# A change to a kernel

A Trainium2 kernel in raw Bass. Each change is traced through the code before it is run; then its result is given, and at the end why.

## The inputs

From the reference program:

~~~python
D_MODEL = 1024
BATCH = 1
SEQ = 512
DEPTH = 2
CHUNK = 64
Q_BLOCK = 128
EPS = 1e-6
SSD_HEAD_DIM = 64
SSD_WIDTH = D_MODEL // 2
SSD_HEADS = SSD_WIDTH // SSD_HEAD_DIM
SSD_GROUPS = 2
SSD_STATE = 64
CONV_WIDTH = 4
XBC_WIDTH = SSD_WIDTH + 2 * SSD_GROUPS * SSD_STATE
POOL_WINDOWS = (2, 4, 8, 16)
POOL_GROUPS = len(POOL_WINDOWS)
POOL_WIDTH = D_MODEL // 4
POOL_GROUP_DIM = POOL_WIDTH // POOL_GROUPS
SB_HEAD_DIM = 64
SB_WIDTH = D_MODEL // 4
SB_HEADS = SB_WIDTH // SB_HEAD_DIM
MIX_WIDTH = SSD_WIDTH + POOL_WIDTH + SB_WIDTH
IN_WIDTH = SSD_WIDTH + XBC_WIDTH + SSD_HEADS + POOL_WIDTH + 3 * SB_WIDTH
PEER_HEADS = 8
PEER_TOPK = 16
N_KEYS = 128
N_EXPERTS = N_KEYS * N_KEYS
PEER_QDIM = 256
PEER_HALF = PEER_QDIM // 2
PEER_BLOCK = 128
kernel_name = "hybrid_ssd_pool_stickbreak_peer"
_drawn_inputs = setup_inputs
def setup_inputs(seed: int = 0):
    key = jax.random.key(seed)
    ks = jax.random.split(key, 22)
    L, D = DEPTH, D_MODEL
    f32 = jnp.float32
    nrm = jax.random.normal
    dt0 = jnp.exp(jax.random.uniform(ks[9], (L, SSD_HEADS), f32,
                                     float(np.log(1e-3)), float(np.log(1e-1))))
    return {
        'x': nrm(ks[0], (BATCH, SEQ, D), f32),
        'c': nrm(ks[1], (BATCH, D), f32),
        'ada_w': nrm(ks[2], (L, D, 6 * D), f32) * (0.5 * D ** -0.5),
        'ada_b': nrm(ks[3], (L, 6 * D), f32) * 0.01,
        'mix_norm_g': 1.0 + 0.05 * nrm(ks[4], (L, D), f32),
        'ffn_norm_g': 1.0 + 0.05 * nrm(ks[5], (L, D), f32),
        'w_in': nrm(ks[6], (L, D, IN_WIDTH), f32) * D ** -0.5,
        'conv_w': nrm(ks[7], (L, CONV_WIDTH, XBC_WIDTH), f32) * CONV_WIDTH ** -0.5,
        'conv_b': nrm(ks[8], (L, XBC_WIDTH), f32) * 0.01,
        'dt_bias': dt0 + jnp.log(-jnp.expm1(-dt0)),
        'a_log': jnp.log(jax.random.uniform(ks[10], (L, SSD_HEADS), f32, 1.0, 16.0)),
        'd_skip': 1.0 + 0.05 * nrm(ks[11], (L, SSD_HEADS), f32),
        'ssd_norm_g': 1.0 + 0.05 * nrm(ks[12], (L, SSD_WIDTH), f32),
        'pool_w': nrm(ks[13], (L, POOL_GROUPS, POOL_GROUP_DIM, POOL_GROUP_DIM), f32) * POOL_GROUP_DIM ** -0.5,
        'pool_scale': 1.0 + 0.1 * nrm(ks[14], (L, POOL_WIDTH), f32),
        'w_out': nrm(ks[15], (L, MIX_WIDTH, D), f32) * MIX_WIDTH ** -0.5,
        'peer_wq': nrm(ks[16], (L, D, PEER_HEADS * PEER_QDIM), f32) * D ** -0.5,
        'peer_keys': nrm(ks[17], (L, PEER_HEADS, 2, N_KEYS, PEER_HALF), f32) * PEER_HALF ** -0.5,
        'peer_u': nrm(ks[18], (L, N_EXPERTS, D), f32) * D ** -0.5,
        'peer_v': nrm(ks[19], (L, N_EXPERTS, D), f32),
        'final_norm_g': 1.0 + 0.05 * nrm(ks[20], (D,), f32),
    }
def setup_inputs(seed=0):
    import zlib
    import numpy as np
    out = dict(_drawn_inputs(seed))
    spreads = {}
    factors = {'conv_b': 3.489}
    for name, (base, spread) in spreads.items():
        noise = np.random.default_rng([zlib.crc32(name.encode()), seed]).standard_normal(out[name].shape)
        drawn = base * np.exp(spread * noise) if base else spread * noise
        out[name] = jnp.asarray(drawn.astype(out[name].dtype))
    for name, factor in factors.items():
        out[name] = (out[name] * factor).astype(out[name].dtype)
    return out
~~~

## The kernel

This version passes the check below. Parts that the changes do not touch are left out, as marked.

~~~python
from contextlib import ExitStack
import concourse.bass as bass
from concourse import mybir
F32 = mybir.dt.float32
F32R = mybir.dt.float32r
U32 = mybir.dt.uint32
ALU = mybir.AluOpType
ACT = mybir.ActivationFunctionType
AX = mybir.AxisListType
P = 128
LAYERS = 2
D = 1024
KT = D // P
T = 512
NT = T // P
# ... lines 16 to 21 left out
N_IN = 18
# ... lines 23 to 34 left out
PAD = 16
PJW = PAD + T
ADA_SETS = 3
ADA_COLS = 2 * D
ADA_GROUPS = ADA_COLS // T
ADA_SLOTS = 3
ADA_CHUNKS = ADA_SETS * KT
ADA_BANK = ((7, 7, 7), (5, 6, 7))
FIRST_ADA = (0, 2, 1, 4, 3, 6, 5, 7)
# ... lines 44 to 65 left out
GATE_LOOP = 8
OH_SLOTS = 4
POOL_LO0 = U0 + 2
GATHER0 = 37
POOL_LO1 = U0 + GATHER0 + 2
def quads_of(n):
    if not GATE0 <= n < GATE1:
        return []
    i = n - GATE0
    first = i // 2 * 3 + i % 2
    return [q for q in ([first] if i % 2 == 0 else [first, first + 1]) if q < QUADS]
assert [q for n in range(N_KEYS) for q in quads_of(n)] == list(range(QUADS))
STORES = 4
STORE_KEYS = N_KEYS // STORES
def stores_of(n):
    return [(c, part) for c in range(GSTORED) for part in range(STORES)
            if (c + 1) * CHUNK_QUADS - 1 in quads_of(n - part)]
assert sum(len(stores_of(n)) for n in range(N_KEYS)) == GSTORED * STORES
RING = 5
UG = HK + EXTRA
# ... lines 86 to 94 stand in the diff
assert sum(U_GATHERS) == UG and U_GATHERS[N_KEYS - 1] == 0, sum(U_GATHERS)
V_GATHERS = [0] + [2 if _b % 7 == 2 else 1 for _b in range(1, N_KEYS - 1)] + [0]
# ... lines 97 to 101 left out
_c = 0
for _n, _w in PARAMS:
# ... lines 104 to 112 stand in the diff
ATT_OUT = (0, 1, 2, 5)
RHS_PARTS = 2 * KT + 1
# ... lines 115 to 118 left out
    def __init__(self, eng, sem, settled=None):
        self.eng, self.sem, self.settled, self.n = eng, sem, settled, 0
# ... lines 121 to 130 left out
def build(nc, xT, cT, final_g, adaw, wst, params, keysT, u_0, u_1, v_0, v_1, g_dram, a_dram, outT):
    u_rows, v_rows = (u_0, u_1), (v_0, v_1)
    ctx = ExitStack()
    with ctx:
        def sb(name, shape, dt=F32, where=ctx):
            return where.enter_context(nc.sbuf_tensor(name, shape, dt))
        def sem(name):
            return ctx.enter_context(nc.semaphore(name))
        ident = sb("ident", [P, P])
# ... lines 140 to 142 left out
        ones = sb("ones", [P, P])
        iota = sb("iota", [P, P])
        inv_count = sb("inv_count", [P, 2, PAD])
        htok2 = sb("htok2", [P, D])
# ... lines 147 to 156 left out
        vacc = sb("vacc", [P, D], where=over_h)
        vacc2 = sb("vacc2", [P, D], where=over_h)
# ... lines 159 to 161 left out
        w_raw = sb("w_raw", [P, RAWS, D])
# ... lines 163 to 165 left out
        ssd_g = tiny[:, 0, 16:20]
        eps_x = tiny[:, 0, 20:21]
# ... lines 168 to 173 stand in the diff
                return first_ada[:, n - 3, :]
            if n < KT:
                rows = Z0 if n == 6 else Q0
                return pj[:, rows:rows + 4, :].rearrange("p a t -> p (a t)")[:, 0:ADA_COLS]
            if n % 2 == 0:
                return nrm[:, :, :].rearrange("p a t -> p (a t)")
            if n < 2 * KT:
                return pj[:, Q0:Q0 + 4, :].rearrange("p a t -> p (a t)")[:, 0:ADA_COLS]
            return h32[:, 0:4, :].rearrange("p a t -> p (a t)")
# ... lines 183 to 191 left out
        pj = sb("pj", [P, N_IN, PJW], where=mixer)
        h32 = sb("h32", [P, KT, T], where=mixer)
        nrm = sb("nrm", [P, 4, T], where=mixer)
        start = ExitStack()
        first_ada = sb("first_ada", [P, 3, ADA_COLS], where=start)
# ... lines 197 to 203 left out
        y_tok = sb("y_tok", [P, NT, T], where=scan)
# ... lines 205 to 221 left out
        raw_rows = pj[:, 0:Z0, :].rearrange("p a t -> p (a t)")
        arg.append(raw_rows[:, 0:WA])
        zs += [raw_rows[:, WA:2 * WA], raw_rows[:, 2 * WA:3 * WA]]
        nlk.append(pj[:, Z0:Z0 + 4, :].rearrange("p a t -> p (a t)")[:, 0:WA])
        mixer.close()
        mixed = h32
# ... lines 228 to 239 left out
        ring = sb("ring", [P, RING, D], where=router)
        htok = sb("htok", [P, D], where=router)
# ... lines 242 to 273 left out
        late = ExitStack()
        sb("late_pad", [P, 22912], where=late)
        ada_buf = sb("ada_buf", [P, ADA_SLOTS, ADA_COLS], where=late)
        sb("to_rows", [P, 29728 - 29056], where=late)
        ada_row = [sb(f"ada_row{s}", [P, T], where=late) for s in range(2)]
        late.close()
        def row_place(n):
            return h32[:, 5 + n, :] if n in (1, 2) else ada_row[n % 2][:, :]
# ... lines 282 to 286 left out
        bank = [ctx.enter_context(nc.psum_tensor(f"bank{i}", [P, T], F32)) for i in range(8)]
# ... lines 288 to 292 left out
        s_gate = sem("layer_may_start")
        s_par = sem("params_in")
# ... lines 295 to 300 stand in the diff
        s_modr = sem("next_modulation_taken")
        s_mod = sem("mod_ready")
        s_raw = [sem(f"w_raw_in{s}") for s in range(RAWS)]
        s_wh = sem("w_hi_ready")
        s_wl = sem("w_lo_ready")
# ... lines 306 to 313 stand in the diff
        s_rows = sem("root_rows_done")
        s_x = sem("x_updated")
# ... lines 316 to 356 left out
        s_yroot = sem("y_root_ready")
        s_ynroot = sem("y_newton_root_ready")
        s_yrows = sem("y_root_rows_done")
# ... lines 360 to 407 left out
        s_out = sem("out_sum_done")
        s_fin = sem("result_ready")
        s_ret = sem("result_stored")
# ... lines 411 to 418 stand in the diff
            sp.dma_start(cond[:, :], cT).then_inc(s_cin, 16)
            for h in range(2):
                half = slice(h * KT // 2, (h + 1) * KT // 2)
# ... lines 422 to 452 left out
            for l in range(LAYERS):
# ... lines 454 to 482 left out
        def _(pool):
            for k in (0, 2, 4, 6):
                pool.dma_start(ada_place(k), adaw[0, k]).then_inc(s_ada0[k], 16)
            pool.memset(ones[:, :], 1.0).then_inc(s_const, 1)
            pool.memset(ident[:, :], 0.0).then_inc(s_const, 1)
# ... lines 488 to 495 left out
            pool.affine_select(out=ident[:, :], in_=ident[:, :], compare_op=ALU.not_equal, fill=1.0,
# ... lines 497 to 503 left out
            def load_ada(l, c):
                n = l * ADA_CHUNKS + c
                if n == KT:
# ... lines 507 to 513 stand in the diff
                pool.dma_start(ada_place(n), adaw[l, c]).then_inc(ada_sem(n)[0], 16)
            for c in range(KT, ADA_CHUNKS):
# ... lines 516 to 523 left out
            def gather(l, k):
# ... lines 525 to 529 left out
                rows = u_rows[l] if k < UG else v_rows[l]
                pool.indirect_dma_start(
                    out=ring[:, n % RING, :], out_offset=None, in_=rows[:, :],
                    in_offset=bass.IndirectOffsetOnAxis(ap=gidx[:, k % UG:k % UG + 1], axis=0)
                ).then_inc(s_g[n % RING], 16)
            for l in range(LAYERS):
                if l == 0:
                    pool.wait_ge(s_rhs, KT + 1)
                    for c in range(ADA_CHUNKS):
# ... lines 539 to 552 left out
        def _(act):
            steps = Steps(act, s_act)
            def hi(l, n):
                g = l * STREAM + n
                if g == LAYERS * STREAM:
# ... lines 558 to 560 left out
                    act.wait_ge(s_tile, g - 1)
                nc.scalar.activation(w_hi[g % 2][:, :, :].rearrange("p a b -> p (a b)"), w_raw[:, g % RAWS, :],
# ... lines 563 to 577 stand in the diff
                for k in range(KT):
                    act.wait_ge(s_nrm, l * 2 * KT + (which * KT + k + 1))
                    nc.scalar.activation(hH[:, k, :], h32[:, k, :], ACT.Identity,
                                         bias=mod[:, 3 * which, k:k + 1]).then_inc(s_hh, 1)
            def ada_rows(at, i):
# ... lines 583 to 586 left out
                nc.scalar.activation(row_place(n), bank[ADA_BANK[at][i]][:, :], ACT.Copy).then_inc(s_arow, 1)
            act.wait_ge(s_cin, 16)
            nc.scalar.activation(tiny[:, 0, 0:KT], cond[:, :], ACT.Silu).then_inc(s_cond, 1)
            for l in range(LAYERS):
                root_table()
                for k in range(KT):
                    if l > 0:
                        act.wait_ge(s_x, (l - 1) * KT + k + 1)
                    elif k % (KT // 2) == 0:
                        act.wait_ge(s_in[k // (KT // 2)], 16)
# ... lines 597 to 603 stand in the diff
                if l == 0:
                    hi(0, 0)
# ... lines 606 to 615 left out
                def att_exps(h):
# ... lines 617 to 622 left out
                    nc.scalar.activation(ez[h % 2][:, :], ez[h % 2][:, :], ACT.Exp, scale=-1.0).then_inc(s_ez, 1)
                def att_logs(h):
                    act.wait_ge(s_ez, l * 4 + h + 1)
                    nc.scalar.activation(ez[h % 2][:, :], ez[h % 2][:, :], ACT.Ln, bias=ones[:, 0:1]).then_inc(s_lg, 1)
                def tile_copy(n):
                    nc.scalar.activation(pj[:, n, PAD:PJW], bank[n % 2][:, :], ACT.Copy).then_inc(s_taken, 1)
                for n in range(N_IN - 1):
# ... lines 630 to 640 left out
                    if n == 2:
                        act.wait_ge(s_dtg, l + 1)
                        nc.scalar.activation(dt_part, bank[4][:, :], ACT.Copy).then_inc(s_dtp, 1)
# ... lines 644 to 651 left out
                    if n == Z0 + 4:
                        act.wait_ge(s_taken, l * TAKEN + Z0 + 4 + 2)
                        nc.scalar.activation(pj[:, Z0:Z0 + 4, PAD:PJW], pj[:, Z0:Z0 + 4, PAD:PJW], ACT.Silu).then_inc(s_zsi, 1)
# ... lines 655 to 661 left out
                nc.scalar.activation(y_tok[:, :, :], xbc[:, 0:4, :], ACT.Square).then_inc(s_ysq, 1)
# ... lines 663 to 667 left out
                nc.scalar.activation(hH[:, 4:6, :], mixed[:, 4:6, :], ACT.Copy).then_inc(s_hh, 1)
                def att_weights(h):
# ... lines 670 to 676 stand in the diff
                nc.scalar.activation(hH[:, 0:4, :], mixed[:, 0:4, :], ACT.Copy).then_inc(s_hh, 1)
                att_exps(2)
# ... lines 679 to 684 left out
                nc.scalar.activation(hH[:, 6, :], mixed[:, 6, :], ACT.Copy).then_inc(s_hh, 1)
# ... lines 686 to 692 left out
                nc.scalar.activation(hH[:, 7, :], mixed[:, 7, :], ACT.Copy).then_inc(s_hh, 1)
# ... lines 694 to 699 left out
                    if k == 3:
                        hi(l, WQ0)
# ... lines 702 to 708 stand in the diff
                    s = n % 2
                    hi(l, WQ0 + n + 2)
                    act.wait_ge(s_sc, l * N_Q + n + 1)
                    nc.scalar.activation(qT[:, s, :], bank[s][:, :], ACT.Copy).then_inc(s_taken, 1)
# ... lines 713 to 718 left out
                for n in range(N_KEYS):
                    for q in quads_of(n):
                        act.wait_ge(s_oh, l * QUADS + q + 1)
                        for t in range(QUAD):
                            oh = oneh[q % OH_SLOTS][:, 1, t, :]
                            ins = nc.scalar.activation(oh, oh, ACT.Copy, scale=idxT[:, 2, q * QUAD + t:q * QUAD + t + 1])
# ... lines 725 to 730 left out
                    if n == 1:
                        act.wait_ge(s_htr, l + 1)
                        for h in range(2):
                            nc.scalar.activation(htok[:, h * T:(h + 1) * T], bank[6 + h][:, :], ACT.Copy).then_inc(s_htv, 1)
                    if n == 2 * PICK_TILES + 1:
                        act.wait_ge(s_htr2, l + 1)
# ... lines 737 to 743 stand in the diff
                        act.wait_ge(s_rtt, l * (NT - 1) + tt - 1)
                        t0 = EXTRA if tt == 2 else 0
                        nc.scalar.activation(idxT[:, :, (tt - 2) * P - EXTRA + t0:(tt - 1) * P - EXTRA],
                                             bank[2][:, 0:3 * P].rearrange("p (a b) -> p a b", a=3)[:, :, t0:P],
                                             ACT.Copy).then_inc(s_idx, 1)
                    for q in quads_of(n):
# ... lines 750 to 754 left out
                        nc.scalar.activation(
                            home[:, :, i * QUAD:(i + 1) * QUAD].rearrange("p e t -> p t e"),
                            bank[2 + q % 2][:, :].rearrange("p (t e) -> p t e", t=QUAD),
                            ACT.Copy).then_inc(s_gv, 1)
                    for c, part in stores_of(n):
                        e = slice(part * STORE_KEYS, (part + 1) * STORE_KEYS)
# ... lines 761 to 763 left out
                    if n >= N_KEYS - 2:
                        b = n - (N_KEYS - 2)
                        act.wait_ge(s_cp, l * N_KEYS + b + 1)
                        nc.scalar.activation(c_hi[:, b, :], coef[:, b, :], ACT.Copy).then_inc(s_chi, 1)
                act.wait_ge(s_gd, l * GATHERS + UG)
                nc.scalar.activation(gcoef[:, :], gact[:, :], ACT.Gelu).then_inc(s_ga, 1)
                for b in range(N_KEYS):
                    if b + 2 < N_KEYS:
                        act.wait_ge(s_cp, l * N_KEYS + b + 3)
                        nc.scalar.activation(c_hi[:, (b + 2) % GROUP, :], coef[:, b % 2, :], ACT.Copy).then_inc(s_chi, 1)
                    if b < N_KEYS - 1:
                        hi(l, EV0 + b + 2)
            root_table()
# ... lines 777 to 783 stand in the diff
            mm = nc.tensor.matmul
            steps = Steps(pe, None, s_pset)
            def project(l, n, s, tokens=None):
                t = slice(0, T) if tokens is None else tokens
# ... lines 788 to 790 left out
                for k in range(KT):
                    for a, b in ((w_hi, hH), (w_hi, hL), (w_lo, hH)):
                        last = mm(bank[s][:, 0:t.stop - t.start], a[s][:, k, :], b[:, k, t],
# ... lines 794 to 796 left out
            def project_pair(l, n, rhs):
# ... lines 798 to 800 left out
                for k in range(KT):
                    pe.wait_ge(s_rhs, rhs + k + 1)
                    for s in range(2):
                        for a, b in ((w_hi, hH), (w_hi, hL), (w_lo, hH)):
                            last = mm(bank[s][:, :], a[s][:, k, :], b[:, k, :],
                                      start=(k == 0 and a is w_hi and b is hH),
                                      stop=(k == KT - 1 and a is w_lo))
# ... lines 808 to 838 stand in the diff
            pe.sem_inc(s_gv, 2)
            pe.wait_ge(s_cond, 1)
            for l in range(LAYERS):
                def ada_chunk(at, c):
                    n = at * ADA_CHUNKS + c
                    i, k = c // KT, c % KT
                    if at == 0 and i >= 1 and k == 0:
                        pe.wait_ge(s_arow, i)
                    first, final = 0, KT - 1
                    if n < KT:
                        first, final = FIRST_ADA[0], FIRST_ADA[-1]
                    pe.wait_ge(*ada_sem(n))
                    for j in range(ADA_GROUPS):
                        last = mm(bank[ADA_BANK[at][i]][32 * j:32 * j + 32, :],
                                  tiny[:, 0, k:k + 1].broadcast_to([P, 32]),
                                  ada_place(n)[:, j * T:(j + 1) * T], start=(k == first), stop=(k == final))
                    last.then_inc(s_adat, 1)
                def modulation(at, i, b):
# ... lines 857 to 859 left out
                    for m in range(T // P):
                        ins = mm(out[:, m, :], row_place(n)[:, m * P:(m + 1) * P], ident[:, 0:P:P // ADA_GROUPS], start=True, stop=True)
                    ins.then_inc(s_adam, 1)
                if l == 0:
                    for c in FIRST_ADA[0:3]:
# ... lines 865 to 874 stand in the diff
                norm_rows(2 * l)
# ... lines 876 to 878 left out
                if l == 0:
                    ada_chunk(0, KT)
                dta = tiny[:, 7, :].rearrange("p (t h) -> p t h", t=NT)
                def dt_groups():
                    pe.wait_ge(s_h32, l + 1)
                    w_dt = PCOL["w_dt"][0]
                    for k in range(KT):
                        last = mm(bank[4][32 * (k % 4):32 * (k % 4) + 32, :],
                                  par[:, w_dt + k * HEADS:w_dt + k * HEADS + 32], h32[:, k, :],
                                  start=(k < 4), stop=(k >= 4))
                    last.then_inc(s_dtg, 1)
                def dt_tokens():
# ... lines 891 to 893 left out
                    for tt in range(NT):
                        last = mm(bank[4][:, tt * HEADS:(tt + 1) * HEADS], dt_part[:, tt * P:(tt + 1) * P], dt_sum,
                                  start=True, stop=True)
                    last.then_inc(s_dtm, 1)
                def decay_sums():
                    pe.wait_ge(s_dta, l + 1)
                    mm(bank[5][:, 64:96], tri_le[:, :], tiny[:, 7, :], start=True, stop=True)
                    mm(bank[5][:, 96:128], ones[:, :], tiny[:, 7, :], start=True, stop=True).then_inc(s_acs, 1)
                def x_tokens(tt):
                    if tt >= 2:
                        pe.wait_ge(s_trv, l * 5 + tt - 1)
                    for j in range(4):
                        last = nc.tensor.transpose(bank[2 + tt % 2][:, j * P:(j + 1) * P],
                                                   xbc[:, j, tt * P:(tt + 1) * P], ident[:, :])
                    last.then_inc(s_tr, 1)
                def b_tokens():
                    pe.wait_ge(s_xbc, l * CONVS + 5)
                    for tt in range(NT):
                        last = nc.tensor.transpose(bank[4][:, tt * P:(tt + 1) * P],
                                                   xbc[:, 4, tt * P:(tt + 1) * P], ident[:, :])
                    last.then_inc(s_tr, 1)
                def c_by_b():
# ... lines 916 to 918 left out
                    for g in range(2):
                        r = slice(64 * g, 64 * g + 64)
                        for tt in range(NT):
                            t = slice(tt * P, (tt + 1) * P)
                            last = mm(bank[5 - 2 * g][:, t], xbc[r, 4, t], xbc[r, 5, t], start=True, stop=True)
                        last.then_inc(s_cb, 1)
                def decay_rows(tt):
                    for g in range(2):
                        if tt >= 1:
                            pe.wait_ge(s_seg, l * 8 + tt * 2 + g - 1)
                        elif g == 0:
                            pe.wait_ge(s_trv, l * 5 + 3)
                        for h in range(4):
                            last = mm(bank[2 if g == 0 else 6][:, h * P:(h + 1) * P],
                                      dta[:, tt, 4 * g + h:4 * g + h + 1].broadcast_to([P, P]), tri_le[:, :],
# ... lines 934 to 1032 left out
                def att_sums(h, rows=range(NT)):
# ... lines 1034 to 1036 left out
                    for i in rows:
                        b, o = ATT_BANK[h % 2][i]
                        for j in range(i, NT):
                            last = mm(bank[b][:, o + (j - i) * P:o + W4[i]], tri_ge[:, :] if j == i else ones[:, :],
                                      nlk[h % 2][:, O4[j]:O4[j] + W4[j]], start=(j == i), stop=(j == NT - 1))
                    if rows[-1] == NT - 1:
                        last.then_inc(s_cum, 1)
                def att_out(h):
                    r = slice(64 * (h % 2), 64 * (h % 2) + 64)
# ... lines 1046 to 1048 left out
                    for i in range(NT):
                        last = mm(bank[ATT_OUT[h]][r, i * P:T], v_tok[:, i, h * HD:(h + 1) * HD],
                                  arg[h % 2][:, O4[i]:O4[i] + W4[i]], start=(i == 0), stop=(i == NT - 1))
                    last.then_inc(s_ay, 1)
                def out_blocks(o, first, ks, t0):
                    for k in range(len(ks)):
                        b = o * len(ks) + k
# ... lines 1056 to 1059 left out
                        for a, r in ((w_hi, hH), (w_hi, hL), (w_lo, hH)):
                            last = mm(bank[o % 2][:, :], a[t % 2][:, c, :], r[:, ks[k], :],
                                      start=(k == 0 and a is w_hi and r is hH),
                                      stop=(k == len(ks) - 1 and a is w_lo))
                        if c == KT - 1:
                            last.then_inc(s_tile, 1)
                        elif k == len(ks) - 1:
# ... lines 1067 to 1081 left out
                for j in range(2):
                    for tt in range(NT):
                        last = nc.tensor.transpose(bank[5 + j][:, tt * P:(tt + 1) * P],
                                                   pj[:, V0 + j, PAD + tt * P:PAD + (tt + 1) * P], ident[:, :])
# ... lines 1086 to 1089 left out
                    modulation(0, 1, 7)
                    modulation(0, 2, 7)
# ... lines 1092 to 1101 stand in the diff
                    pe.wait_ge(s_modt, 1)
# ... lines 1103 to 1113 stand in the diff
                att_scores(3)
# ... lines 1115 to 1128 left out
                out_early(7)
                pe.wait_ge(s_rhs, l * RHS_PARTS + KT + 1)
# ... lines 1131 to 1142 stand in the diff
                    pe.wait_ge(s_taken, l * TAKEN + n + (WQ0 + 3))
                    pe.wait_ge(s_scv, l * N_Q + n + 1)
                    for tt in range(NT):
                        last = mm(bank[2 + s][:, tt * P:(tt + 1) * P], qT[:, s, tt * P:(tt + 1) * P],
# ... lines 1147 to 1149 left out
                for n in range(N_Q - 1):
# ... lines 1151 to 1153 left out
                    if l == 0:
                        for c in chunks_of(n):
                            ada_chunk(1, c)
                        if n == 7:
                            modulation(1, 0, 4)
                def u_tile(n, s):
                    project(l, U0 + n, s, tokens=slice(TG, T))
                def route_rows(tt):
                    pe.wait_ge(s_rt, l * (NT - 1) + tt)
                    for a in range(3):
                        last = nc.tensor.transpose(bank[2][:, a * P:(a + 1) * P], route[:, a, :], ident[:, :])
                    last.then_inc(s_rtt, 1)
# ... lines 1166 to 1174 stand in the diff
                    mm(bank[3][:, 0:3 * HK], spread[0:32, :],
                       route[0:32, :, :].rearrange("p a j -> p (a j)"), start=True, stop=True).then_inc(s_xtr, 1)
# ... lines 1177 to 1185 left out
                for k in range(KT):
                    last = nc.tensor.transpose(bank[6 + k // 4][:, k % 4 * P:(k % 4 + 1) * P], h32[:, k, 0:P], ident[:, :])
# ... lines 1188 to 1203 left out
                per = GATE_LOOP // 2 * 3
                def gate_tiles(i, tiles):
                    for j in range(tiles):
                        u_tile(i * GATE_LOOP + (GATE0 + j), j % 2)
                        for u in quads_of(GATE0 + j):
# ... lines 1209 to 1211 left out
                            for t in range(QUAD):
                                last = mm(bank[2 + u % 2][:, t * P:(t + 1) * P], oneh[u % OH_SLOTS][:, 0, t, :],
                                          oneh[u % OH_SLOTS][:, 1, t, :], start=True, stop=True)
                            last.then_inc(s_gm, 1)
                loops = (GATE1 - GATE0) // GATE_LOOP
                with pe.Fori(0, loops) as i:
                    gate_tiles(i, GATE_LOOP)
                for n in range(GATE0 + loops * GATE_LOOP, GATE1):
                    u_tile(n, n % 2)
                    for u in quads_of(n):
# ... lines 1222 to 1224 left out
                        for t in range(QUAD):
                            last = mm(bank[2 + u % 2][:, t * P:(t + 1) * P], oneh[u % OH_SLOTS][:, 0, t, :],
# ... lines 1227 to 1231 left out
                def v_block(b, j, first=False, final=False):
# ... lines 1233 to 1235 left out
                    for k in (2, 3, 4, 5, 6, 7, 0, 1) if first else range(KT):
                        if first and k < 2:
                            pe.wait_ge(s_taken, l * TAKEN + TAKEN + 1 + k)
                        for w, c in ((w_hi, c_hi), (w_hi, c_lo), (w_lo, c_hi)):
                            last = mm(bank[k][:, TG:T], w[j % 2][:, k, :], c[:, j, :],
                                      start=(first and w is w_hi and c is c_hi), stop=(final and w is w_lo))
                        if final:
                            if k == 0:
                                pe.wait_ge(s_gd, (l + 1) * GATHERS)
                            nc.tensor.transpose(bank[k][:, 0:P], vacc[:, k * P:(k + 1) * P], ident[:, :])
                            last = mm(bank[k][:, P:TG], vacc2[:, k * P:(k + 1) * P], token_of[:, :], start=True, stop=True)
# ... lines 1247 to 1252 left out
                for j in range(GROUP):
                    v_block(j, j, first=(j == 0))
                with pe.Fori(1, GROUPS - 1) as g:
                    for j in range(GROUP):
                        v_block(g * GROUP + j, j)
# ... lines 1258 to 1264 stand in the diff
            steps = Steps(dve, s_dve, s_dset)
            link = steps.link
            v = nc.vector
            def lo(l, n):
                g = l * STREAM + n
                if g == LAYERS * STREAM or g == LAYERS * STREAM + 1:
# ... lines 1271 to 1277 left out
            def inv_root(psum, count, c):
                link(v.scalar_tensor_tensor(nrm[:, 3, c], nrm[:, 2, c], -0.5, nrm[:, 2, c], ALU.mult, ALU.mult))
                link(v.scalar_tensor_tensor(nrm[:, 3, c], psum, count * EPS, nrm[:, 3, c], ALU.add, ALU.mult))
# ... lines 1281 to 1287 stand in the diff
                                           ALU.mult, ALU.mult).then_inc(s_nrm, 1)
                dve.wait_ge(s_rows, 2 * l + which + 1)
                scaled(0)
                scaled(1)
                for k in range(KT):
                    dve.wait_ge(s_hh, l * HI_PARTS + (which * (KT + 4) + k + 1))
                    v.scalar_tensor_tensor(hL[:, k, :], h32[:, k, :], mod[:, 3 * which, k:k + 1],
# ... lines 1295 to 1304 left out
            v.reduce_sum(dt_sum, ident[:, :].rearrange("p (j r) -> p r j", j=4)[:, 0:HEADS, :], AX.X).then_inc(s_const, 1)
            v.reduce_sum(slot_of[:, :], ident[:, :].rearrange("p (s j) -> p s j", s=PH), AX.X)
            v.reduce_sum(token_of[:, :], ident[:, :].rearrange("p (s j) -> p j s", s=PH), AX.X)
            v.memset(eps_x, D * EPS).then_inc(s_const, 1)
            v.memset(eps_y, 2 * P * EPS).then_inc(s_const, 1)
            v.memset(tiny[:, 15, 0:1], 0.0).then_inc(s_gate, 1)
            for l in range(LAYERS):
                dve.wait_ge(s_par, (l + 1) * 16)
                v.memset(pj[:, 0:CONVS, 0:PAD], 0.0)
                v.memset(pj[:, XP0:XP0 + 2, 0:PAD], 0.0)
# ... lines 1315 to 1324 left out
                link(v.tensor_scalar(gs[:, 0, :], gs[:, 0, :], float(D) ** 0.5, None, ALU.mult))
# ... lines 1326 to 1329 left out
                for k in range(KT):
                    ins = v.tensor_scalar(h32[:, k, :], h32[:, k, :], mod[:, 0, k:k + 1], None, ALU.add)
                ins.then_inc(s_h32, 1)
                q = lambda n: tiny[:, n, :]
                def conv(j):
                    dve.wait_ge(s_taken, l * TAKEN + (XS0 + j + 3))
                    src = lambda w: pj[:, XS0 + j, PAD - 3 + w:PJW - 3 + w]
                    link(v.tensor_scalar(xbc[:, j, :], src(0), cw[:, j, 0:1], pcol("conv_b")[:, j:j + 1],
                                         ALU.mult, ALU.add))
                    for w in (1, 2):
                        link(v.scalar_tensor_tensor(xbc[:, j, :], src(w), cw[:, j, w:w + 1], xbc[:, j, :],
                                                    ALU.mult, ALU.add))
                    v.scalar_tensor_tensor(xbc[:, j, :], src(3), cw[:, j, 3:4], xbc[:, j, :],
# ... lines 1343 to 1383 left out
                def cb_masked():
                    for g in range(2):
                        dve.wait_ge(s_cb, l * 2 + g + 1)
                        v.tensor_tensor(cbm[:, g, :, :], bank[5 - 2 * g][:, :].rearrange("p (t c) -> p t c", t=NT),
                                        tri_le[:, :].unsqueeze(1).broadcast_to([P, NT, P]), ALU.mult).then_inc(s_cbv, 1)
# ... lines 1389 to 1405 left out
                def scan_matrix(tt):
# ... lines 1407 to 1410 left out
                    for g in range(2):
                        dve.wait_ge(s_exp, l * 8 + tt * 2 + g + 1)
                        v.tensor_tensor(smat[:, g, :].rearrange("p (h c) -> p h c", h=4),
                                        seg[:, g, :].rearrange("p (h c) -> p h c", h=4),
                                        cbm[:, g, tt, :].unsqueeze(1).broadcast_to([P, 4, P]), ALU.mult).then_inc(s_sm, 1)
                def scan_taken(tt):
# ... lines 1417 to 1430 left out
                    if tt == 0:
                        v.tensor_copy(y_tok[:, tt, :], bank[3][:, :]).then_inc(s_yv, 1)
                    else:
# ... lines 1434 to 1438 left out
                        v.tensor_tensor(y_tok[:, tt, :], y_tok[:, tt, :], bank[3][:, :], ALU.add).then_inc(s_yv, 1)
# ... lines 1440 to 1448 left out
                for n in range(N_IN):
# ... lines 1450 to 1494 left out
                    if n == 10:
                        for p0, j, src in ((0, 0, pool_a), (64, 0, pool_b)):
                            averaged(p0, j, src)
                        link(v.tensor_tensor(pool_c[:, 1, 7:], pool_b[:, 1, 7:], pool_b[:, 1, 3:PJW - 4], ALU.add))
                    if n == 11:
                        link(v.tensor_tensor(pool_a[:, 1, 15:], pool_c[:, 1, 15:], pool_c[:, 1, 7:PJW - 8], ALU.add))
                        for p0, j, src in ((0, 1, pool_c), (64, 1, pool_a)):
                            ins = averaged(p0, j, src)
# ... lines 1503 to 1510 left out
                for j in range(4):
                    v.tensor_tensor(xbc[:, j, :], xbc[:, j, :], pj[:, Z0 + j, PAD:PJW], ALU.mult).then_inc(s_ygv, 1)
# ... lines 1513 to 1540 left out
                def att_taken(h):
                    r = slice(64 * (h % 2), 64 * (h % 2) + 64)
                    dve.wait_ge(s_ay, l * 4 + h + 1)
# ... lines 1544 to 1550 stand in the diff
                        ins = v.scalar_tensor_tensor(mixed[:, j, :], xbc[:, j, :], ssd_g[:, j:j + 1],
                                                     bank[g][:, :], ALU.mult, ALU.mult)
# ... lines 1553 to 1603 left out
                link(v.tensor_scalar(gs[:, 1, :], gs[:, 1, :], float(D) ** 0.5, None, ALU.mult))
# ... lines 1605 to 1639 left out
                v.tensor_copy(htok2[:, :].rearrange("p (k s j) -> p k s j", k=KT, s=PH),
                              h32[:, :, P:TG].unsqueeze(2).broadcast_to([P, KT, PH, EXTRA])).then_inc(s_hsh, 1)
# ... lines 1642 to 1649 left out
                for n in range(N_Q + 1):
                    first = second = 0
                    if n < N_Q - 1:
                        lo(l, WQ0 + n + 3)
                    if n < N_Q:
                        dve.wait_ge(s_sc, l * N_Q + n + 3)
                        steps.settle()
                        first = mark(each(lambda tt: v.max(topv[:, tt, n, 0:8], scored(n, tt))))
                    if n >= 2:
                        dve.wait_ge(s_dve, listed)
                        first = mark(index_rows(n - 2))
# ... lines 1661 to 1664 left out
                    if n < N_Q:
                        dve.wait_ge(s_dve, first)
# ... lines 1667 to 1832 left out
            dve.wait_ge(s_rows, 2 * LAYERS + 1)
# ... lines 1834 to 1894 left out
~~~

## The check

Each version is built for the chip and then run in the instruction-level simulator with its race detector on. The run must end, and the outputs must be finite and agree with the reference within bounds. A version can fail by a data race, a semaphore race, a deadlock, NaN or inf, wrong values, a read of memory that it has not written, or a refusal by the build. The simulator fills memory that was never written with NaN and refuses most reads of bytes that still belong to an earlier tile. The race detector takes semaphore waits and drains, with what follows from them, as order. Queue order serves between TensorE's matmuls and transposes, except in the row-tile case below; on another engine it does not order a compute instruction's write after an earlier compute instruction's read, whatever the distance. It also counts as data races, when nothing orders them, two engines on one PSUM bank and 32-partition quadrant, reads included; two matmuls from different row tiles of one tiling mode into one bank and quadrant; and two Pool instructions in which different Q7 cores both read or both write the same 16 partitions, the cores being counted from each operand's start partition. A wait on an engine's compute instruction covers its earlier compute instructions. Most reads of SBUF or PSUM bytes last written under another tensor's name are refused, padding included.

## Change 1, to the kernel above

~~~diff
--- before.py
+++ after.py
@@ -86,9 +86,9 @@
 GATHERS = 2 * UG
 U_GATHERS = [0] * N_KEYS
 for _n in range(GATHER0, GATE0):
-    U_GATHERS[_n] = 2
+    U_GATHERS[_n] = 2 if _n < GATHER0 + 4 else 1
 for _n in range(GATE0, GATE1):
-    U_GATHERS[_n] = 2 if len(quads_of(_n + 1)) < 2 or _n % GATE_LOOP == 0 else 1
+    U_GATHERS[_n] = 2 if len(quads_of(_n + 1)) < 2 or _n % GATE_LOOP == 0 or _n % 16 == 12 else 1
 for _n in range(GATE1, N_KEYS - 1):
     U_GATHERS[_n] = 2 if _n % 3 == 2 else 1
 U_GATHERS[GATHER0] += UG - sum(U_GATHERS)
@@ -104,9 +104,9 @@
     PCOL[_n] = (_c, _w)
     _c += _w
 NPAR = _c
-GAP_ADA = ADA_SLOTS
+GAP_ADA = 5
 def chunks_of(n):
-    return [GAP_ADA + 2 * n, GAP_ADA + 2 * n + 1] if n < 6 else [n + 9]
+    return [GAP_ADA + 2 * n, GAP_ADA + 2 * n + 1] if n < 4 else [n + 9]
 assert [c for n in range(N_Q - 1) for c in chunks_of(n)] == list(range(GAP_ADA, ADA_CHUNKS))
 Y_BANK = (3, 4, 5, 2)
 ATT_BANK = (((2, 0), (3, 0), (4, 0), (3, 384)), ((5, 0), (6, 0), (7, 0), (6, 384)))
@@ -168,6 +168,10 @@
         eps_y = tiny[:, 0, 21:22]
         dt_sum = tiny[:, 0, 24:32]
         def ada_place(n):
+            late = n - ADA_CHUNKS
+            if ADA_SLOTS <= late < GAP_ADA:
+                rows = 4 * (late - ADA_SLOTS)
+                return pj[:, rows:rows + 4, :].rearrange("p a t -> p (a t)")[:, 0:ADA_COLS]
             if n < 3 or n >= ADA_CHUNKS:
                 return ada_buf[:, n % ADA_SLOTS, :]
             if n < 6:
@@ -295,6 +299,7 @@
         s_keys = sem("keys_in")
         s_ada0 = [sem(f"first_ada_in{k}") for k in range(KT)]
         s_ada = [sem(f"ada_in{s}") for s in range(ADA_SLOTS)]
+        s_gap = [sem(f"gap_ada_in{s}") for s in range(GAP_ADA - ADA_SLOTS)]
         s_adat = sem("ada_chunks_multiplied")
         s_arow = sem("ada_rows_taken")
         s_adam = sem("modulation_done")
@@ -306,8 +311,6 @@
         s_tile = sem("tile_done")
         s_taken = sem("tile_taken")
         s_sq = sem("squares_ready")
-        s_gsum = sem("square_group_sums_done")
-        s_part = sem("square_group_sums_taken")
         s_ssum = sem("square_sum_done")
         s_root = sem("root_ready")
         s_nroot = sem("newton_root_ready")
@@ -411,8 +414,11 @@
         def ada_sem(n):
             if n < KT:
                 return s_ada0[n], 16
+            in_gap = lambda m: ADA_SLOTS <= m - ADA_CHUNKS < GAP_ADA
+            if in_gap(n):
+                return s_gap[n - ADA_CHUNKS - ADA_SLOTS], 16
             s = n % ADA_SLOTS
-            return s_ada[s], 16 * len([m for m in range(s, n + 1, ADA_SLOTS) if m >= KT])
+            return s_ada[s], 16 * len([m for m in range(s, n + 1, ADA_SLOTS) if m >= KT and not in_gap(m)])
         block = ctx.enter_context(nc.Block())
         @block.sync
         def _(sp):
@@ -507,7 +513,7 @@
                     pool.wait_ge(s_nrm, KT)
                 if n > KT and n < ADA_CHUNKS:
                     pool.wait_ge(s_adat, n - 1)
-                elif n >= ADA_CHUNKS:
+                elif ADA_CHUNKS <= n < ADA_CHUNKS + ADA_SLOTS or n >= ADA_CHUNKS + GAP_ADA:
                     pool.wait_ge(s_adat, n - ADA_SLOTS + 1)
                 if n == 2 * KT + 1:
                     pool.wait_ge(s_dtg, 1)
@@ -563,15 +569,12 @@
                                      ACT.Copy).then_inc(s_wh, 1)
             def norm_square(k):
                 nc.scalar.activation(h32[:, k, :], x[:, k, :], ACT.Square).then_inc(s_sq, 1)
-            def norm_part(m):
-                act.wait_ge(s_gsum, m + 1)
-                nc.scalar.activation(nrm[:, 1, :], bank[2][:, :], ACT.Copy, scale=1.0 / 32).then_inc(s_part, 1)
             def seed_root(psum, c, eps, sem_out):
                 steps.link(nc.scalar.activation(nrm[:, 0, c], psum, ACT.Ln, bias=eps))
                 nc.scalar.activation(nrm[:, 2, c], nrm[:, 0, c], ACT.Exp, scale=-0.5).then_inc(sem_out, 1)
             def norm_root(m):
                 act.wait_ge(s_ssum, m + 1)
-                seed_root(bank[3][:, 0:NT], slice(0, NT), eps_x, s_root)
+                seed_root(bank[3][:, 0:P], slice(0, P), eps_x, s_root)
             def root_table():
                 nc.scalar.preload_act_table_set("natural_log_exp_and_others")
             def normed_hi(l, which):
@@ -597,7 +600,6 @@
                     norm_square(k)
                 if l > 0:
                     hi(l, 1)
-                norm_part(2 * l)
                 if l == 0:
                     act.wait_ge(s_const, 16)
                 norm_root(2 * l)
@@ -670,7 +672,7 @@
                     act.wait_ge(s_arg, l * 4 + h + 1)
                     nc.scalar.activation(arg[h % 2][:, :], arg[h % 2][:, :], ACT.Exp).then_inc(s_w, 1)
                 act.wait_ge(s_yss, l + 1)
-                seed_root(bank[1][:, 0:2 * NT], slice(2 * NT, 4 * NT), eps_y, s_yroot)
+                seed_root(bank[1][:, 0:2 * P], slice(P, 3 * P), eps_y, s_yroot)
                 att_weights(0)
                 att_weights(1)
                 act.wait_ge(s_ymix, l + 1)
@@ -702,7 +704,6 @@
                 act.wait_ge(s_taken, l * TAKEN + WQ0 + 2)
                 norm_square(KT - 1)
                 hi(l, WQ0 + 1)
-                norm_part(2 * l + 1)
                 norm_root(2 * l + 1)
                 normed_hi(l, 1)
                 for n in range(N_Q):
@@ -737,7 +738,7 @@
                         for h in range(2):
                             nc.scalar.activation(htok2[:, h * T:(h + 1) * T], bank[6 + h][:, :], ACT.Copy).then_inc(s_htv, 1)
                     tt, m = n // PICK_TILES, n % PICK_TILES
-                    if tt < NT and m == (6 if tt == 0 else 4):
+                    if tt < NT and m == 6:
                         act.wait_ge(s_shift, l * NT + tt + 1)
                         nc.scalar.activation(bestv[:, :, :], bestv[:, :, :], ACT.Exp).then_inc(s_gexp, 1)
                     if 2 <= tt <= NT and m == 1:
@@ -777,7 +778,6 @@
             for k in range(KT):
                 act.wait_ge(s_x, (LAYERS - 1) * KT + k + 1)
                 norm_square(k)
-            norm_part(2 * LAYERS)
             norm_root(2 * LAYERS)
         @block.tensor
         def _(pe):
@@ -808,31 +808,23 @@
                         if k == KT - 1:
                             last.then_inc(s_tile, 1)
             def norm_groups(m):
-                pe.wait_ge(s_sq, m * KT + 4)
-                for j in range(4):
-                    last = mm(bank[2][32 * j:32 * j + 32, :], ones[:, 0:32], h32[:, j, :], start=True, stop=True)
-                last.then_inc(s_gsum, 1)
-            def token_sums(src, first=False, last=False):
-                if first:
-                    mm(bank[3][:, 0:NT], ident[P // 2:P, :], ident[P // 2:P, 0:NT], start=True, stop=False)
-                for tb in range(NT):
-                    ins = mm(bank[3][:, tb:tb + 1], src[:, tb * P:(tb + 1) * P], ones[:, 0:1],
-                             start=False, stop=last and tb == NT - 1)
-                if last:
-                    ins.then_inc(s_ssum, 1)
-            def norm_sums(m, ks):
-                for k in ks:
-                    if k == 6:
-                        pe.wait_ge(s_part, m + 1)
-                        token_sums(nrm[:, 1, :])
-                    pe.wait_ge(s_sq, m * KT + k + 1)
-                    token_sums(h32[:, k, :], first=(k == 4), last=(k == KT - 1))
+                for k in range(KT):
+                    if k >= 4:
+                        pe.wait_ge(s_sq, m * KT + k + 1)
+                    elif k == 0:
+                        pe.wait_ge(s_sq, m * KT + 4)
+                    for j in range(NT):
+                        last = mm(bank[3][32 * j:32 * j + 32, 0:P], ones[:, 0:32], h32[:, k, j * P:(j + 1) * P],
+                                  start=(k == 0), stop=(k == KT - 1))
+                last.then_inc(s_ssum, 1)
+            def root_rows(out, c):
+                for j in range(NT):
+                    last = mm(out[:, j * P:(j + 1) * P], ident[:, 32 * j:32 * j + 1].broadcast_to([P, P]),
+                              nrm[:, 2, c:c + P], start=True, stop=True)
+                return last
             def norm_rows(m):
                 pe.wait_ge(s_nroot, m + 1)
-                for tb in range(NT):
-                    ins = mm(bank[2][:, tb * P:(tb + 1) * P], nrm[:, 2, tb:tb + 1].broadcast_to([P, P]), ident[:, :],
-                             start=True, stop=True)
-                ins.then_inc(s_rows, 1)
+                root_rows(bank[2], 0).then_inc(s_rows, 1)
             pe.sem_inc(s_taken, 2)
             pe.sem_inc(s_scv, 2)
             pe.sem_inc(s_sc, 2)
@@ -865,10 +857,8 @@
                         ada_chunk(0, c)
                     pe.wait_ge(s_const, 11)
                 norm_groups(2 * l)
-                norm_sums(2 * l, (4, 5))
                 if l == 0:
                     ada_chunk(0, FIRST_ADA[3])
-                norm_sums(2 * l, (6, 7))
                 if l == 0:
                     for c in FIRST_ADA[4:]:
                         ada_chunk(0, c)
@@ -1092,10 +1082,10 @@
                 pe.wait_ge(s_ysq, l + 1)
                 pe.wait_ge(s_taken, l * TAKEN + N_IN + 2)
                 for g in range(2):
-                    for tb in range(NT):
-                        for k in range(2):
-                            last = mm(bank[1][:, g * NT + tb:g * NT + tb + 1], y_tok[:, 2 * g + k, tb * P:(tb + 1) * P],
-                                      ones[:, 0:1], start=(k == 0), stop=(k == 1))
+                    for k in range(2):
+                        for j in range(NT):
+                            last = mm(bank[1][32 * j:32 * j + 32, g * P:(g + 1) * P], ones[:, 0:32],
+                                      y_tok[:, 2 * g + k, j * P:(j + 1) * P], start=(k == 0), stop=(k == 1))
                 last.then_inc(s_yss, 1)
                 pe.wait_ge(s_vtv, l + 1)
                 if l == 0:
@@ -1103,11 +1093,7 @@
                 att_sums(1, range(0, 1))
                 pe.wait_ge(s_ynroot, l + 1)
                 for g in range(2):
-                    for tb in range(NT):
-                        c = (2 + g) * NT + tb
-                        last = mm(bank[g][:, tb * P:(tb + 1) * P], nrm[:, 2, c:c + 1].broadcast_to([P, P]), ident[:, :],
-                                  start=True, stop=True)
-                    last.then_inc(s_yrows, 1)
+                    root_rows(bank[g], (1 + g) * P).then_inc(s_yrows, 1)
                 att_sums(1, range(1, NT))
                 att_scores(2)
                 att_out(0)
@@ -1131,12 +1117,12 @@
                 for o in range(N_OUT):
                     out_late(o)
                 norm_groups(2 * l + 1)
-                norm_sums(2 * l + 1, (4, 5, 6, 7))
                 if l == 0:
-                    ada_chunk(1, 0)
+                    for c in range(2):
+                        ada_chunk(1, c)
                 norm_rows(2 * l + 1)
                 if l == 0:
-                    for c in range(1, GAP_ADA):
+                    for c in range(2, GAP_ADA):
                         ada_chunk(1, c)
                 pe.wait_ge(s_keys, (l + 1) * 16)
                 def scores(n, s):
@@ -1166,9 +1152,8 @@
                 def extra_rhs():
                     pe.wait_ge(s_htv, l * 4 + 2)
                     for k in range(KT):
-                        last = mm(bank[6 + k // 4][:, k % 4 * P:(k % 4 + 1) * P],
-                                  htok2[:, k * P:(k + 1) * P], ident[:, :],
-                                  start=True, stop=True)
+                        last = nc.tensor.transpose(bank[6 + k // 4][:, k % 4 * P:(k % 4 + 1) * P],
+                                                   htok2[:, k * P:(k + 1) * P], ident[:, :])
                     last.then_inc(s_htr2, 1)
                 def extra_rows():
                     pe.wait_ge(s_rt, l * (NT - 1) + 1)
@@ -1258,7 +1243,6 @@
                 for j in range(GROUP):
                     v_block(N_KEYS - GROUP + j, j, final=(j == GROUP - 1))
             norm_groups(2 * LAYERS)
-            norm_sums(2 * LAYERS, (4, 5, 6, 7))
             norm_rows(2 * LAYERS)
         @block.vector
         def _(dve):
@@ -1281,7 +1265,7 @@
                 return v.scalar_tensor_tensor(nrm[:, 2, c], nrm[:, 3, c], 1.5, nrm[:, 2, c], ALU.add, ALU.mult)
             def normed(m):
                 dve.wait_ge(s_root, m + 1)
-                inv_root(bank[3][:, 0:NT], D, slice(0, NT)).then_inc(s_nroot, 1)
+                inv_root(bank[3][:, 0:P], D, slice(0, P)).then_inc(s_nroot, 1)
             def modulated(l, which):
                 def scaled(k):
                     v.scalar_tensor_tensor(h32[:, k, :], x[:, k, :], gs[:, which, k:k + 1], bank[2][:, :],
@@ -1544,7 +1528,7 @@
                     v.tensor_copy(mixed[r, 6 + h // 2, :], bank[ATT_OUT[h]][r, :]).then_inc(s_ayv, 1)
                 def y_root():
                     dve.wait_ge(s_yroot, l + 1)
-                    inv_root(bank[1][:, 0:2 * NT], 2 * P, slice(2 * NT, 4 * NT)).then_inc(s_ynroot, 1)
+                    inv_root(bank[1][:, 0:2 * P], 2 * P, slice(P, 3 * P)).then_inc(s_ynroot, 1)
                 def y_normed(g):
                     dve.wait_ge(s_yrows, l * 2 + g + 1)
                     for j in (2 * g, 2 * g + 1):
~~~

### Trace

1. Hunks in order.
- `U_GATHERS`: fewer from key 41 up to GATE0, more at `_n % 16 == 12`.
- `GAP_ADA` becomes 5; `chunks_of` follows.
- `ada_place`: chunks 27 and 28 go to `pj` rows 0:4 and 4:8. New `s_gap` (two semaphores); `s_gsum` and `s_part` go. `ada_sem` skips gap chunks, and the Pool wait skips 27 and 28.
- ACT: `norm_part` removed; `seed_root` on `bank[3][:, 0:P]` and `bank[1][:, 0:2 * P]`; gate Exp always at `m == 6`.
- PE: `norm_groups` sums in four column tiles of bank 3; `root_rows` added; y sums in bank 1; two ada chunks before `norm_rows`; `extra_rhs` uses a transpose.
- DVE: `inv_root` widths.

2. Values of the new norm. For block j, `ones[:, 0:32]` against `h32[:, k, j*P:(j+1)*P]` writes partitions 32j to 32j+31, columns 0:128, with start at k=0 and stop at k=7. Each row holds the sum of squares for tokens 128j+t. Does j=1's start wipe j=0's partial sum? The Trainium skill's PSUM page limits the clear to bank and written quadrant, and each j owns one quadrant. All 128 partitions are filled, so Ln reads no unwritten word. The old 1/32 scale only undid the replication of the group sums. `D * EPS` still matches a plain sum.

3. `root_rows`: the stationary operand is column 32j of `ident` broadcast to 128 columns, so out[m, t] = `nrm[32j, 2, c+t]`. For j=3 that is partition 96, tokens 384 to 511. Right values, finite inputs everywhere. The stationary broadcast has the form already used by `dta[...]`, and fp32 column tiles have the form of `dt_groups`.

4. The y norm. g=0 uses columns 0:128 of bank 1 with k=0 starting and k=1 stopping. g=1 starts afterwards in columns 128:256; its start clears bits of the finished g=0, whose data stays. Root slices are `nrm` columns 128:384, below 512, and `root_rows(bank[g], (1 + g) * P)` reads 128:256 and 256:384. PE overwrites bank 1 only after `s_ynroot`, which follows the DVE read. The count `2 * P` matches two feature tiles.

5. Is bank 3 free earlier than before? Its first write moves from behind `s_sq` m*8+5 to m*8+4. For m=2, squares 0 to 3 each waited `s_x` k+1, so x updates 0 to 3 are complete, the one for tile 3 included; the v sums for tile 3 sit in bank 3. For m=1 the last attention use of bank 3 is head 2, and PE has since passed `pe.wait_ge(s_rhs, l * RHS_PARTS + KT + 1)`. Readers of the new sums: ACT after `s_ssum`, DVE after `s_root`. PE touches bank 3 again only after `s_nroot`. In between it multiplies chunks in bank 7 (layer 0) or bank 5 (m=1), so no bank is shared.

6. Waits removed: `s_gsum` on ACT, `s_part` on PE. Row 1 of `nrm` is no longer written by the norm, so nothing is owed to them. ACT's write of `nrm` rows 0 and 2 still follows `s_ssum`. Waits on squares 5 to 8 remain through `if k >= 4`. `s_ssum` and `s_rows` still rise by one per norm, so DVE's `2 * LAYERS + 1` is reached.

7. Wider `nrm` writes: could they strike a chunk? Even chunks 8 to 22 fill all of `nrm`, so the old narrow writes needed the same order. The load of chunk 8 waits `s_nrm` ≥ 8, behind `s_rows`, so behind PE's read of row 2.

8. Chunk numbers. `chunks_of`: n=0 gives 5, 6; n=3 gives 11, 12; n=4 gives 13; n=14 gives 23. The assertion holds. `modulation(1, 0, 4)` at n=7 needs chunks 0 to 7, complete at n=1. Chunk 8 enters bank 6 at n=1 instead of n=2; head 3, the last user of that bank in attention, is over. Chunk 16 still falls at n=7.

9. Slots and semaphores. Chunk 29 (slot 2) waits `s_adat` ≥ 27, so 26 is done. Chunk 30 (slot 0) waits 28; the last slot 0 user is 24. Chunk 31 waits 29; its predecessor is 25. Chunk 32 waits 30, covering 29. For n=30, the list is 9, 12, 15, 18, 21, 24, 30, so 112; the loads on `s_ada[0]` agree. Chunks 27 and 28 each have a semaphore with one increment of 16. No cycle: each load that waits on `s_adat` waits for an earlier chunk, and PE multiplies them in order.

10. `pj` as a destination. Flat columns 0:2048 and 2112:4160 cover `arg[1]` (0:WA) and two more `raw_rows` slices. Can the DMA land while attention still reads them? Pool first does `pool.wait_ge(s_rhs, KT + 1)`. RHS_PARTS is 17, that is 8 + 1 + 8, so count 9 is the mix's right-hand side, which needs head 3's output and hence `s_ay` 4, after `att_out(3)` read `arg[1]`. The increment line itself is left out. Write and read both use the name `pj`. Layer 1 clears the pads again.

11. Does a router tensor write those bytes before `ada_chunk(1, 4)`? `ring` and `htok` are written from gathers and key 1 on, much later. The queries are projected after the chunks, as far as the printed order shows. Places of keys and the small tables are left out, so this stays open without printed evidence of a clash.

12. Gathers. The adjustment at GATHER0 keeps the sum at UG. HK=128 and EXTRA=16 make UG 144. GATE0 is left out; about 44 fits the old total. Then three are dropped (41 to 43), four are added (44, 60, 76, 92), and GATHER0 loses one: not negative. PE's Fori holds no gather work, so period 16 harms no loop there.

13. Exp at `m == 6` for tt≥1, two keys later. ACT waits `s_shift`, already given. Could DVE block on `s_gexp` and starve ACT? Its lines are left out. Query code issues `lo` three tiles ahead, and tt=0 already ran with 6, so slack is plausible but not shown.

14. `extra_rhs`: an fp32 transpose of `htok2` blocks equals the product with `ident`; the output is fp32 in PSUM, with no accumulation.

15. Forecast: the printed lines hold together. The riskiest new access is the DMA of chunks 27 and 28 into `pj`, closed by `pool.wait_ge(s_rhs, KT + 1)`. What remains is a clash with an unseen router tensor (a race or a stale read), then a stall over `s_gexp`. A pass is expected.

Verdict before the run: it passes the check (chance of passing: 80 in 100).

### Result

The version passed the check. It also gave the right result on a Trainium2 chip.

## Why change 1 passed

A near version failed with a data race:

~~~text
PsumBankConflict: PSUM bank conflict (core 0): PE WRITE(bank3) and the earlier DVE READ(bank3) both use PSUM bank 3, partitions 0-31, and nothing orders them: the earlier instruction is DVE instruction #2174 and engine PE is only synchronized with DVE instructions through #2171.
[cut]
~~~

From that version to this one:

~~~diff
--- before.py
+++ after.py
@@ -810,5 +810,8 @@
             def norm_groups(m):
                 for k in range(KT):
-                    pe.wait_ge(s_sq, m * KT + k + 1)
+                    if k >= 4:
+                        pe.wait_ge(s_sq, m * KT + k + 1)
+                    elif k == 0:
+                        pe.wait_ge(s_sq, m * KT + 4)
                     for j in range(NT):
                         last = mm(bank[3][32 * j:32 * j + 32, 0:P], ones[:, 0:32], h32[:, k, j * P:(j + 1) * P],
~~~

The easiest place to break was the first write of the new column-tiled sum: `norm_groups` now opens in `bank[3][32 * j:32 * j + 32, 0:P]`. The final V sums also use every bank, `bank[k]` for tile k, so bank 3 holds tile 3 until DVE has read it. The line that keeps it right is `pe.wait_ge(s_sq, m * KT + 4)` at k = 0. ACT raises `s_sq` for tile 3 only after `act.wait_ge(s_x, ... + k + 1)` with k = 3, so four x updates are complete.

The near version waited only for `m * KT + 1` before that write. One square covers one x update. Its message has PE writing bank 3, partitions 0-31 (the j = 0 tile), synchronized with DVE through #2171, while the unordered read is #2174. The gap of three fits updates 0 and 3. That pairing is only likely, since the message prints no operands and the update lines are left out. It fits m = 2, where squares follow x updates of a V sum.

The deciding rule is bank and quadrant ordering between two engines. It stands in the message and in the Trainium skill's PSUM page, which calls such a collision a hardware error even at different addresses. The near version was not run on a chip; this one gave the right result there.

The trace in hindsight. Step 5 decided it: "x updates 0 to 3 are complete, the one for tile 3 included". Of the two norms that follow a V sum, it names only m = 2; `norm_groups(2 * LAYERS)`, m = 4, rests on the same wait. Recounted: slot 0 gives seven loads up to chunk 30, 112; chunk 29 waits 27; `chunks_of` runs from 5 to 23; `RHS_PARTS` is 17.

Steps 10 to 13 leaned on left-out lines: the width `WA`, the `s_rhs` increment, the router tensors' places, `GATE0` near 44, and the `s_gexp` slack. The pass settles these for this version: no clash in `pj`, the gather sum holds, and Exp at `m == 6` stalls nothing.

To carry over. When a matmul group's first write moves to an earlier loop trip, check that the wait before that first write covers the other engine's last read of the same PSUM bank and quadrant, not just the readiness of its own operand.
